# A change to a kernel

A Trainium2 kernel in Tile. Each change is traced through the code before it is run; then its result is given, and at the end why.

## The inputs

From the reference program:

~~~python
D_MODEL = 1024
BATCH = 1
SEQ = 512
DEPTH = 2
N_EVEN = (DEPTH + 1) // 2
N_ODD = DEPTH // 2
EPS = 1e-6
NEG_INF = -1e30
Q_BLOCK = 128
FOX_WIDTH = D_MODEL // 2
FOX_HEAD_DIM = 64
FOX_HEADS = FOX_WIDTH // FOX_HEAD_DIM
SC_WIDTH = D_MODEL - FOX_WIDTH
SC_GROUPS = SC_WIDTH // 64
SC_K = 3
AB_IN = 3 * FOX_WIDTH + FOX_HEADS + 3 * SC_WIDTH
LRU_WIDTH = D_MODEL
LRU_BW = 256
LRU_BLOCKS = LRU_WIDTH // LRU_BW
RG_CONV_K = 4
RG_C = 8.0
RG_MIN_RAD = 0.9
RG_MAX_RAD = 0.999
MEM_LEN = 256
MEM_HEADS = 4
MEM_HEAD_DIM = D_MODEL // MEM_HEADS
D_FF = ((8 * D_MODEL // 3 + 255) // 256) * 256
kernel_name = "fox_shortconv_rglru_sandwich_hybrid"
_drawn_inputs = setup_inputs
def setup_inputs(seed: int = 0) -> dict:
    key = jax.random.key(seed)
    ks = iter(jax.random.split(key, 40))
    dense = lambda shape, fan_in: jax.random.normal(next(ks), shape, jnp.float32) * (fan_in ** -0.5)
    gain = lambda shape: 1.0 + 0.02 * jax.random.normal(next(ks), shape, jnp.float32)
    small = lambda shape: 0.01 * jax.random.normal(next(ks), shape, jnp.float32)
    x = jax.random.normal(next(ks), (BATCH, SEQ, D_MODEL), jnp.float32)
    mem = jax.random.normal(next(ks), (BATCH, MEM_LEN, D_MODEL), jnp.float32)
    rad = jax.random.uniform(next(ks), (N_ODD, LRU_WIDTH), jnp.float32, RG_MIN_RAD, RG_MAX_RAD)
    c_lam = -jnp.log(jnp.expm1(-jnp.log(rad) / RG_C))
    return {
        "x": x,
        "mem": mem,
        "g_mix_pre": gain((DEPTH, D_MODEL)),
        "g_mix_post": gain((DEPTH, D_MODEL)),
        "g_cross_pre": gain((DEPTH, D_MODEL)),
        "g_mem": gain((DEPTH, D_MODEL)),
        "g_cross_post": gain((DEPTH, D_MODEL)),
        "g_ffn_pre": gain((DEPTH, D_MODEL)),
        "g_ffn_post": gain((DEPTH, D_MODEL)),
        "w_xq": dense((DEPTH, D_MODEL, D_MODEL), D_MODEL),
        "w_xkv": dense((DEPTH, D_MODEL, 2 * D_MODEL), D_MODEL),
        "w_xo": dense((DEPTH, D_MODEL, D_MODEL), D_MODEL),
        "w_ffn_gu": dense((DEPTH, D_MODEL, 2 * D_FF), D_MODEL),
        "w_ffn_down": dense((DEPTH, D_FF, D_MODEL), D_FF),
        "ab_w_in": dense((N_EVEN, D_MODEL, AB_IN), D_MODEL),
        "ab_b_f": jax.random.uniform(next(ks), (N_EVEN, FOX_HEADS), jnp.float32, 2.0, 5.0),
        "ab_conv_w": dense((N_EVEN, SC_K, SC_WIDTH), SC_K),
        "ab_w_out": dense((N_EVEN, D_MODEL, D_MODEL), D_MODEL),
        "c_w_in": dense((N_ODD, D_MODEL, 2 * LRU_WIDTH), D_MODEL),
        "c_conv_w": dense((N_ODD, RG_CONV_K, LRU_WIDTH), RG_CONV_K),
        "c_conv_b": small((N_ODD, LRU_WIDTH)),
        "c_w_a": dense((N_ODD, LRU_BLOCKS, LRU_BW, LRU_BW), LRU_BW),
        "c_b_a": small((N_ODD, LRU_BLOCKS, LRU_BW)),
        "c_w_i": dense((N_ODD, LRU_BLOCKS, LRU_BW, LRU_BW), LRU_BW),
        "c_b_i": small((N_ODD, LRU_BLOCKS, LRU_BW)),
        "c_lam": c_lam,
        "c_w_out": dense((N_ODD, LRU_WIDTH, D_MODEL), LRU_WIDTH),
    }
def setup_inputs(seed=0):
    import zlib
    import numpy as np
    out = dict(_drawn_inputs(seed))
    spreads = {}
    factors = {'g_mix_post': 2.845,
     'g_cross_pre': 3.239,
     'g_cross_post': 2.915,
     'g_ffn_pre': 2.957,
     'g_ffn_post': 4.167,
     'c_conv_b': 3.391,
     'c_b_a': 49.107,
     'c_b_i': 24.685}
    for name, (base, spread) in spreads.items():
        noise = np.random.default_rng([zlib.crc32(name.encode()), seed]).standard_normal(out[name].shape)
        drawn = base * np.exp(spread * noise) if base else spread * noise
        out[name] = __import__('jax').numpy.asarray(drawn.astype(out[name].dtype))
    for name, factor in factors.items():
        out[name] = (out[name] * factor).astype(out[name].dtype)
    return out
~~~

## The kernel

This version passes the check below. Parts that the changes do not touch are left out, as marked.

~~~python
from contextlib import ExitStack, nullcontext
import concourse.bass as bass
import concourse.tile as tile
from concourse import mybir
from concourse.masks import make_identity
from concourse._compat import with_exitstack
F32 = mybir.dt.float32
F32R = mybir.dt.float32r
BF16 = mybir.dt.bfloat16
AF = mybir.ActivationFunctionType
ALU = mybir.AluOpType
PE = mybir.EngineType.PE
P = 128
SEQ = 512
D = 1024
KT = D // P
NT = SEQ // P
MEM = 256
FF = 2816
NFF = FF // P
FOXW = 512
TAIL = 8
COPIES = 3
HOOKS = 0, 2
G = 14
SB = 8
GB = 6
WS = 4
MID = 3
WARM = 13
WARM2 = 4
WHI = 4
WLO = 4
EPS = 1e-6
GELU_C = 0.7978845608028654
RG_C = 8.0
@with_exitstack
def trunk_kernel(ctx: ExitStack, tc: tile.TileContext, a: dict, out: bass.AP):
    nc = tc.nc
    ctx.enter_context(tc.manual_schedule(engines={PE}))
    const = ctx.enter_context(tc.tile_pool(name="const", bufs=1))
    xpool = ctx.enter_context(tc.tile_pool(name="xpool", bufs=1))
    gpool = ctx.enter_context(tc.tile_pool(name="gpool", bufs=G))
    wst = ctx.enter_context(tc.tile_pool(name="wst", bufs=WS))
    wlo = ctx.enter_context(tc.tile_pool(name="wlo", bufs=WLO))
    whi = ctx.enter_context(tc.tile_pool(name="whi", bufs=WHI))
    gains = ctx.enter_context(tc.tile_pool(name="gains", bufs=GB))
    sp = ctx.enter_context(tc.tile_pool(name="sp", bufs=SB))
    tiny = ctx.enter_context(tc.tile_pool(name="tiny", bufs=20))
    psA = ctx.enter_context(tc.tile_pool(name="psA", bufs=4, space=bass.MemoryType.PSUM))
    psB = ctx.enter_context(tc.tile_pool(name="psB", bufs=4, space=bass.MemoryType.PSUM))
    dram = ctx.enter_context(tc.tile_pool(name="dram", bufs=1, space=bass.MemoryType.DRAM))
    def bankA():
        return psA.tile([P, 512], F32, tag="A", name="bA")
    def bankB():
        return psB.tile([P, 512], F32, tag="B", name="bB")
    def group(name):
        return gpool.tile([P, 4, 512], F32R, tag="g", name=name)
    def sbuf(name, n=512):
        return sp.tile([P, 516], F32, tag="s", name=name)[:, :n]
    def f(ap):
        return ap.bitcast(F32)
    ident = const.tile([P, P], F32, name="ident")
    make_identity(nc, ident)
    mask = const.tile([P, P], F32, name="mask")
# ... lines 66 to 70 left out
    junk = const.tile([P, 512], BF16, name="junk")
# ... lines 72 to 77 left out
    nhalf = const.tile([P, 1], F32, name="nhalf")
    nc.gpsimd.memset(nhalf, -0.5)
    x = [xpool.tile([P, D], F32, name=f"x{t}", tag=f"x{t}") for t in range(NT)]
    def load_x(t):
        nc.sync.dma_start(out=x[t], in_=a["x"][0, t * P:(t + 1) * P, :])
    def load_gain(ap, engine=nc.scalar):
        gs = []
        for hf in range(2):
            g = gains.tile([P, 512], F32, tag="gain", name="gain")
            engine.dma_start(out=g, in_=ap[hf * 512:(hf + 1) * 512].partition_broadcast(P))
            gs.append(g)
        return gs
    def split_w(st, nk, c):
        hi = whi.tile([P, nk, c], F32R, tag="wh", name="wh")
        lo = wlo.tile([P, nk, c], F32R, tag="wl", name="wl")
        split_out(st, hi, lo)
        return hi, lo
    def load_raw(w, k0, nk, c0, c):
        st = wst.tile([P, nk, c], F32, tag="st", name="st")
        pace(nc.sync.dma_start(
            out=st, in_=w.rearrange("(k p) n -> p k n", p=P)[:, k0:k0 + nk, c0:c0 + c]
        ))
        return st
    def load_w(w, k0, nk, c0, c):
        return split_w(load_raw(w, k0, nk, c0, c), nk, c)
    def load_rows(w, k0, n, c0):
        lo, hi = group("rl"), group("rh")
        for j in range(0, n, 2):
            js = slice(j, j + 2)
            split_out(load_raw(w, k0 + j, 2, c0, 512), hi[:, js, :], lo[:, js, :])
        return hi, lo
# ... lines 109 to 111 left out
    def pace(load):
        loads[0] += 1
        if loads[0] > 0 and loads[0] % (COPIES + 1) and copies:
            with tc.issue_after(load.ins):
                copies.pop(0)()
    def spend(n, behind=None):
        if behind is not None:
            pool[0] = nc.gpsimd.tensor_copy(out=stats("at")[:, 0:1], in_=behind).ins
        for _ in range(min(n, len(adds))):
            with tc.issue_after(pool[0]):
                pool[0] = adds.pop(0)().ins
# ... lines 123 to 136 left out
    bf = const.tile([8, 1], F32, name="bf")
    chan = const.tile([P, P], F32, name="chan")
    def ch(name, i, n=1):
        return chan[:, off[name] + i:off[name] + i + n]
    def log1p(e, w, s):
        nc.vector.tensor_scalar_add(out=w, in0=e, scalar1=2.0)
        nc.vector.reciprocal(out=w, in_=w)
# ... lines 144 to 154 left out
    lamc = const.tile([P, 8], F32, name="lamc")
    lamh = const.tile([P, 8], F32, name="lamh")
    hba = const.tile([P, 16], F32, name="hba")
# ... lines 158 to 163 left out
        ps = bankB()
# ... lines 165 to 177 left out
    def sumsq(src, acc):
        nc.scalar.activation(out=junk, in_=src, func=AF.Square, accum_out=acc)
    def rstd(st):
        nc.vector.tensor_scalar(
            out=st[:, 2:3], in0=st[:, 0:1], scalar1=1.0 / D, scalar2=EPS,
            op0=ALU.mult, op1=ALU.add,
        )
        nc.vector.scalar_tensor_tensor(
            out=st[:, 3:4], in0=st[:, 1:2], scalar=1.0 / D, in1=st[:, 2:3],
            op0=ALU.mult, op1=ALU.add,
        )
        pool[0] = nc.gpsimd.tensor_tensor(out=st[:, 4:5], in0=st[:, 3:4], in1=nhalf, op=ALU.pow).ins
        return st[:, 4:5]
    def stats(name):
        return tiny.tile([P, 8], F32, tag="st", name=name)
    def row_stats(xt, both=False):
        st = stats("pre")
        for hf in range(2):
            src = xt[:, hf * 512:(hf + 1) * 512]
            if both and hf:
                nc.vector.tensor_tensor_reduce(
                    out=sbuf("sq"), in0=src, in1=src, scale=1.0, scalar=0.0, op0=ALU.mult, op1=ALU.add,
                    accum_out=st[:, hf:hf + 1],
                )
            else:
                sumsq(src, st[:, hf:hf + 1])
        return rstd(st)
    def scaled(xt, g, r):
        hs = []
        for hf in range(2):
            h = sbuf("h")
            sl = slice(hf * 512, (hf + 1) * 512)
            nc.vector.scalar_tensor_tensor(
                out=h, in0=xt[:, sl], scalar=r, in1=g[hf], op0=ALU.mult, op1=ALU.mult
            )
            hs.append(h)
        return hs
    def prenorm(xt, g):
        return scaled(xt, g, row_stats(xt))
    class Feat:
        def __init__(self, hi, lo):
            self.hi, self.lo = hi, lo
    def new_hT():
        hi = [group("hTh") for _ in range(2)]
        lo = [group("hTl") for _ in range(2)]
        ft = Feat([hi[k // 4][:, k % 4, :] for k in range(KT)], [lo[k // 4][:, k % 4, :] for k in range(KT)])
        ft.ghi, ft.glo, ft.raw = hi, lo, None
        return ft
    def new_quads():
        ft = Feat(None, None)
        ft.quads = [[group("hTq") for _ in range(2)] for _ in range(2)]
        ft.raw = None
        return ft
    def dst_T(hT, hf, t):
        if hT.hi:
            sl = slice(t * P, (t + 1) * P)
            return hT.ghi[hf][:, :, sl], hT.glo[hf][:, :, sl]
        q, c = hT.quads[hf][t // 2], t % 2 * P
        return q[:, :, c:c + P], q[:, :, 256 + c:256 + c + P]
    def half_T(hT, k, half):
        if hT.hi:
            cols = slice(half * 256, half * 256 + 256)
            return hT.hi[k][:, cols], hT.lo[k][:, cols]
        q = hT.quads[k // 4][half][:, k % 4, :]
        return q[:, 0:256], q[:, 256:512]
    def put_T(hT, t, hs, bank=bankB, halves=(0, 1)):
        for hf in halves:
            ps = bank()
# ... lines 246 to 260 left out
        ps = bankB()
# ... lines 262 to 272 left out
    def mm3(ps, wh, wl, xh, xl, first, last):
        nc.tensor.matmul(out=ps, lhsT=wh, rhs=xh, start=first, stop=False)
        nc.tensor.matmul(out=ps, lhsT=wh, rhs=xl, start=False, stop=False)
        nc.tensor.matmul(out=ps, lhsT=wl, rhs=xh, start=False, stop=last)
    def w_chunk(w, c0):
        return [load_w(w, 4 * kh, 4, c0, 256) for kh in range(2)]
    def ws_steps(w, c0, hT, then):
        ws = w_chunk(w, c0)
        banks = [bankA() for _ in range(2)]
        for kh in range(2):
            wh, wl = ws[kh]
            for m, ps in enumerate(banks):
                for kk in range(4):
                    k = 4 * kh + kk
                    ms = slice(m * P, (m + 1) * P)
                    mm3(ps, wh[:, kk, ms], wl[:, kk, ms], hT.hi[k], hT.lo[k], k == 0, k == KT - 1)
                    yield 1
        then(banks)
    def ws_gemm(w, c0, hT):
        got = []
        for _ in ws_steps(w, c0, hT, got.extend):
            pass
        return got
# ... lines 296 to 298 left out
        def advance():
            nonlocal need, done, alive
            done = 0
            try:
                need = next(side)
            except StopIteration:
                alive = False
# ... lines 306 to 342 left out
    class Winograd:
        def __init__(self, hT):
            self.hT = hT
        def sums(self):
# ... lines 347 to 360 left out
            return steps
        def split_steps(self, src, to):
            return (lambda: nc.scalar.copy(out=to[0], in_=src),
                    lambda: nc.vector.tensor_tensor(out=to[1], in0=src, in1=f(to[0]), op=ALU.subtract))
        def load(self, w, c0):
            raw = f(group("wr")).rearrange("p a (b c) -> p (a b) c", c=256)
            rows = w.rearrange("(k p) n -> p k n", p=P)
            r = raw[:, 0:4, :], raw[:, 4:8, :]
            for kh in range(2):
                pace(nc.sync.dma_start(out=r[kh], in_=rows[:, 4 * kh:4 * kh + 4, c0:c0 + 256]))
            return r
        def prepare(self, r):
# ... lines 373 to 375 left out
            tt = wst.tile([P, 4, 256], F32, tag="st", name="tt")
            def parts_g():
                g = group("wg").rearrange("p a (b c) -> p (a b) c", c=256)
                return g[:, 0:4, :], g[:, 4:8, :]
            def parts_w(n):
                return (whi.tile([P, 4, n], F32R, tag="wh", name="wh"),
                        wlo.tile([P, 4, n], F32R, tag="wl", name="wl"))
# ... lines 383 to 395 left out
        def stream(self, chunks, extra, then, side):
# ... lines 397 to 410 left out
                def do(*names):
                    for s in names:
                        if s in steps:
                            steps[s]()
                def product(ps, a, b):
                    (hi, lo), (wt, ms) = self.parts[a], ws[b]
                    for k in range(4):
                        mm3(ps, wt[0][:, k, ms], wt[1][:, k, ms], hi[:, k, :], lo[:, k, :], k == 0, k == 3)
                    return ps
# ... lines 420 to 448 left out
            tail()
    def split_out(src, hi, lo, scale=None):
        if scale is None:
            nc.scalar.copy(out=hi, in_=src)
            nc.vector.tensor_tensor(out=lo, in0=src, in1=f(hi), op=ALU.subtract)
        else:
            nc.scalar.mul(out=hi, in_=src, mul=scale)
            nc.vector.scalar_tensor_tensor(
                out=lo, in0=src, scalar=scale, in1=f(hi), op0=ALU.mult, op1=ALU.subtract
            )
    class OutProj:
        def __init__(self, w, y, nk, g_post, g_pre, hT, first=bankA, second=bankB, final=False):
            self.w, self.y, self.nk = w, y, nk
            self.gains = g_post, g_pre
            self.hT, self.final = hT, final
            self.first, self.second = first, second
            self.banks = None
            self.tails = {}
            self.gate = None
            self.hs = [None] * NT
        def mm(self, ps, t, wt, kk, k, first, last):
            ts = slice(t * P, (t + 1) * P)
            wh, wl = wt
            yh, yl = self.y.hi[k][:, ts], self.y.lo[k][:, ts]
            nc.tensor.matmul(out=ps, lhsT=yh, rhs=wh[:, kk, :], start=first, stop=False)
            nc.tensor.matmul(out=ps, lhsT=yh, rhs=wl[:, kk, :], start=False, stop=False)
            nc.tensor.matmul(out=ps, lhsT=yl, rhs=wh[:, kk, :], start=False, stop=last)
# ... lines 476 to 495 left out
        def half0(self, ks, first, last):
            for _ in self.half0_steps(ks, first, last):
                pass
        def load_tail(self, k):
            self.tails[k] = load_rows(self.w, k, min(4, self.nk - k), 512)
# ... lines 501 to 538 left out
        def next(self, t, after=()):
            with ExitStack() as order:
                for ins in after:
                    order.enter_context(tc.issue_after(ins))
                self.hs[t] = prenorm(x[t], self.g_pre)
        def transpose(self, t, bank=bankB):
            return put_T(self.hT, t, self.hs[t], bank)
        def hook(self, m):
            if m == HOOKS[0]:
                self.next(NT - 1, self.transpose(2))
            elif m == HOOKS[1]:
                self.transpose(3)
    class DownProj(OutProj):
        NJ = NFF // 2
        NG = (NFF + 3) // 4
        ORDER = (("a11", "b11"), ("a22", "t4"), ("n3", "t3"), ("s2", "t2"), ("n1", "t1"), ("a12", "b21"), ("n4", "b22"))
        RAW = {"b11": (0, 0), "b12": (0, 1), "b21": (1, 0), "b22": (1, 1)}
        A = {"a21": 0, "n3": 0, "a11": 1, "n1": 1, "a22": 2, "s2": 2, "n4": 2, "a12": 3}
        SUMS = {"n3": ("a21", "a11"), "s2": ("a22", "n3"), "n1": ("a11", "s2"), "n4": ("a12", "s2")}
        GROUPS = 0, 1, 2, 4, 3, 5
        KEPT = 4
        def __init__(self, layer, g_post, g_pre, hT, final):
            super().__init__(a["w_ffn_down"][layer], None, NFF, g_post, g_pre, hT, final=final)
            self.sums = {n: dram.tile([self.NJ * P, 512], F32, name=f"{n}_{layer}") for n in ("t1", "t2", "t3", "t4")}
            self.y = dram.tile([P, self.NG, 4, 2, 256], F32, name=f"y_{layer}")
            self.raw, self.parts, self.st, self.wt, self.stg = {}, {}, {}, {}, {}
            self.items = [(pr, i) for pr in self.ORDER for i in self.GROUPS]
            self.follow = self.follow_w = None
            self.hs_ = {}
        def rows(self, name, j0, j1):
            if name in self.RAW:
                t, c = self.RAW[name]
                return self.w.rearrange("(j t p) n -> t p j n", t=2, p=P)[t][:, j0:j1, c * 512:c * 512 + 512]
            return self.sums[name].rearrange("(j p) n -> p j n", p=P)[:, j0:j1, :]
        def plan(self):
            for js in ((0, 2), (2, 4), (4, 6), (6, 8), (8, self.NJ)):
                for to, frm, add in (("t3", "b12", "b22"), ("t2", "b11", "t3"), ("t4", "b21", "t2"), ("t1", "b11", "b12")):
                    copies.append(lambda to=to, frm=frm, js=js: nc.sync.dma_start(
                        out=self.rows(to, *js), in_=self.rows(frm, *js)))
                    adds.append(lambda to=to, add=add, js=js: nc.gpsimd.dma_start(
                        out=self.rows(to, *js), in_=self.rows(add, *js), accum_op=ALU.add))
        def raw_group(self, i):
            if i not in self.raw:
                self.raw[i] = f(group("yb"))
            return self.raw[i]
        def y_rows(self, jp):
            if jp >= self.NJ - 2:
                j = jp % 2 * 256
                v = self.raw_group(jp // 2)[:, :, j:j + 256].rearrange("p (m h) c -> p m h c", h=2)
            else:
                v = self.stg[jp] = wst.tile([P, 2, 2, 256], F32, tag="st", name="yr")
            return [v[:, m] for m in range(2)]
        def put_y(self, jp):
            if jp in self.stg:
                pool[0] = nc.gpsimd.dma_start(out=self.y[:, jp // 2, :, jp % 2, :],
                                              in_=self.stg[jp].rearrange("p m h c -> p (m h) c")).ins
                if jp:
                    spend(1)
        def load_y(self, i):
            if i == (self.NJ - 2) // 2:
                nc.gpsimd.dma_start(out=self.raw_group(i)[:, :, 0:256], in_=self.y[:, i, :, 0, :])
            else:
                nc.gpsimd.dma_start(out=self.raw_group(i), in_=self.y[:, i].rearrange("p o j c -> p o (j c)"))
        def width(self, i):
            return 256 * min(2, self.NJ - 2 * i)
        def operand(self, name, i):
            return self.raw[i][:, self.A[name], 0:self.width(i)]
        def sub(self, o, n):
            x_, y_ = self.SUMS[o]
            i = self.GROUPS[n]
            nc.vector.tensor_tensor(
                out=self.operand(o, i), in0=self.operand(x_, i), in1=self.operand(y_, i), op=ALU.subtract)
        def a_parts(self, u):
            (name, _), i = self.items[u]
            if u % 2 == 0:
                self.parts[u // 2] = group("ya")
            g, n = self.parts[u // 2], self.width(i)
            return self.operand(name, i), g[:, u % 2 * 2, 0:n], g[:, u % 2 * 2 + 1, 0:n]
        def hi_a(self, u):
            src, hi, _ = self.a_parts(u)
            nc.scalar.copy(out=hi, in_=src)
            self.hs_[u] = src, hi
        def lo_a(self, u):
            g = self.parts[u // 2]
            src, hi = self.hs_[u]
            nc.vector.tensor_tensor(out=g[:, u % 2 * 2 + 1, 0:src.shape[-1]], in0=src, in1=f(hi), op=ALU.subtract)
        def load_b(self, s):
            (_, name), i = self.items[s]
            j0, j1 = 2 * i, min(2 * i + 2, self.NJ)
            self.st[s] = wst.tile([P, j1 - j0, 512], F32, tag="st", name="st")
            nc.sync.dma_start(out=self.st[s], in_=self.rows(name, j0, j1))
        def hi_b(self, s):
# ... lines 631 to 635 left out
            if keep >= 0:
                if keep % 2 == 0:
                    self.kept = group("rh"), group("rl")
                self.wt[s] = [g[:, keep % 2 * 2:keep % 2 * 2 + n, :] for g in self.kept]
            else:
                self.wt[s] = [pool.tile([P, n, 512], F32R, tag=tag, name=tag) for pool, tag in ((whi, "wh"), (wlo, "wl"))]
            nc.scalar.copy(out=self.wt[s][0], in_=self.st[s])
        def lo_b(self, s):
            if s < len(self.items):
                hi, lo = self.wt[s]
                nc.vector.tensor_tensor(out=lo, in0=self.st[s], in1=f(hi), op=ALU.subtract)
        def hi_f(self, n):
            w, c0s = self.follow_w
            if n == 0:
                self.follow = [[None, None] for _ in c0s]
            c, kh = n // 2, n % 2
            st = load_raw(w, 4 * kh, 4, c0s[c], 256)
            hi = whi.tile([P, 4, 256], F32R, tag="wh", name="wh")
            lo = wlo.tile([P, 4, 256], F32R, tag="wl", name="wl")
            self.follow[c][kh] = hi, lo
            self.fst = getattr(self, "fst", []) + [st]
            nc.scalar.copy(out=hi, in_=st)
        def lo_f(self, n):
            hi, lo = self.follow[n // 2][n % 2]
            nc.vector.tensor_tensor(out=lo, in0=self.fst[n], in1=f(hi), op=ALU.subtract)
        def mms(self, s, ts, banks):
            (_, _), i = self.items[s]
            wh, wl = self.wt[s]
# ... lines 664 to 666 left out
            for jj in range(n):
                for t in ts:
                    cs = slice(jj * 256 + t * P, jj * 256 + t * P + P)
                    yh, yl = g[:, s % 2 * 2, cs], g[:, s % 2 * 2 + 1, cs]
                    nc.tensor.matmul(out=banks[t], lhsT=yh, rhs=wh[:, jj, :], start=first and jj == 0, stop=False)
                    nc.tensor.matmul(out=banks[t], lhsT=yh, rhs=wl[:, jj, :], start=False, stop=False)
                    nc.tensor.matmul(out=banks[t], lhsT=yl, rhs=wh[:, jj, :], start=False, stop=last and jj == n - 1)
        def square(self, t, hf, src):
            if t not in self.sq:
                self.sq[t] = stats("post")
            sumsq(src, self.sq[t][:, hf:hf + 1])
        def gain(self, hf, c, to=None):
            nc.vector.tensor_tensor(out=c if to is None else to, in0=c, in1=self.g_post[hf], op=ALU.mult)
        def root(self, t):
            self.r[t] = rstd(self.sq[t])
        def first_half(self, t):
            st = self.sq[t]
            nc.vector.tensor_scalar(out=st[:, 2:3], in0=st[:, 0:1], scalar1=1.0 / D, scalar2=EPS, op0=ALU.mult, op1=ALU.add)
        def last_root(self, t):
            st = self.sq[t]
            nc.scalar.activation(out=st[:, 3:4], in_=st[:, 1:2], func=AF.Sqrt, scale=1.0 / D, bias=st[:, 2:3])
            nc.vector.reciprocal(out=st[:, 4:5], in_=st[:, 3:4])
            self.r[t] = st[:, 4:5]
        def add(self, t, c):
            r = self.r[t]
            for hf in range(2):
                xs = x[t][:, hf * 512:(hf + 1) * 512]
                nc.vector.scalar_tensor_tensor(out=xs, in0=c[hf], scalar=r, in1=xs, op0=ALU.mult, op1=ALU.add)
                if self.final:
                    engine = nc.gpsimd if t < 2 else nc.scalar if (t, hf) == (3, 1) else nc.sync
                    engine.dma_start(out=out[0, t * P:(t + 1) * P, hf * 512:(hf + 1) * 512], in_=xs)
        def square_x(self, t):
            self.sq[t] = stats("pre")
            for hf in range(2):
                sumsq(x[t][:, hf * 512:(hf + 1) * 512], self.sq[t][:, hf:hf + 1])
        def scale(self, t):
            self.hs[t] = scaled(x[t], self.g_pre, self.r[t])
        def scale_raw(self, t):
            self.hs[t] = [sbuf("h") for _ in range(2)]
            for hf, h in enumerate(self.hs[t]):
                nc.scalar.mul(out=h, in_=x[t][:, hf * 512:(hf + 1) * 512], mul=self.r[t])
        def run(self):
            N, M, KEPT = self.NG, len(self.items), self.KEPT
# ... lines 710 to 713 left out
            self.sq, self.r = {}, {}
            g1, g2 = f(group("c1")), f(group("c2"))
            p1, q, v, c21 = ([g[:, 2 * h + t, :] for t in range(2)] for g in (g1, g2) for h in range(2))
            bk = {}
            at = {g: [] for g in range(M + 1)}
            def do(g, *fns):
                at[g].extend(fns)
            made = 3
            for g in range(M):
                if g + 2 <= M - KEPT:
                    do(g, lambda g=g: self.lo_b(g + 2))
                if g + 3 <= M - KEPT:
                    do(g, lambda g=g: self.hi_b(g + 3))
                for u in range(made, min(made + (2 if g < 2 else 1), M)):
                    do(g, lambda u=u: self.lo_a(u))
                    if u + 1 < M:
# ... lines 730 to 734 left out
            for n, (g, h) in enumerate(((36, 36), (36, 37), (37, 37))):
                do(g, lambda n=n: self.hi_b(M - 3 + n))
                do(h, lambda n=n: self.lo_b(M - 3 + n))
            do(N, lambda: [nc.scalar.copy(out=p1[t], in_=bk[0][t]) for t in range(2)])
            do(4 * N, lambda: [tt(q[t], bk[3][t], p1[t], ALU.subtract) for t in range(2)])
            do(4 * N + 1, lambda: [tt(v[t], bk[2][t], q[t], ALU.add) for t in range(2)])
# ... lines 741 to 759 left out
            if not self.final:
                do(6 * N + 1, lambda: self.lo_f(1))
            banks_of = bankB, bankB, bankA, bankA, bankB, bankA, bankB
            for g in range(M - KEPT + 1):
                p = g // N
# ... lines 765 to 775 left out
            def total(t):
                tt(q[t], bk[6][t], q[t], ALU.add)
                self.square(2 + t, 1, q[t])
# ... lines 779 to 785 left out
            if not more:
                self.first_half(3)
                nc.scalar.activation(out=junk[:, 0:1], in_=self.sq[3][:, 2:3], func=AF.Sqrt)
            if more:
                self.pairs(2, 3)
# ... lines 791 to 809 left out
            if more:
                self.square_x(3)
                self.scale(2)
                self.root(3)
        def pairs(self, *js):
            for j in js:
                put_T_pair(self.hT, self.hs, j, "gp")
        def hook(self, m):
            if m == 2:
                put_T(self.hT, 2, self.hs[2], halves=(0,))
                self.scale(3)
                put_T(self.hT, 2, self.hs[2], halves=(1,))
            elif m == 3:
                put_T(self.hT, 3, self.hs[3], halves=(1,))
        def mid(self, m):
            if m == 3:
                put_T(self.hT, 3, self.hs[3], halves=(0,))
    memT = dram.tile([P, KT, MEM], F32, name="memT")
    def memory_rows():
        mg = group("mem")
        for t in range(2):
            st = stats("mem")
            mt = [f(mg)[:, 2 * t + hf, :] for hf in range(2)]
            for hf in range(2):
                nc.sync.dma_start(
                    out=mt[hf], in_=a["mem"][0, t * P:(t + 1) * P, hf * 512:(hf + 1) * 512]
                )
                sumsq(mt[hf], st[:, hf:hf + 1])
            r = rstd(st)
            for hf in range(2):
                nc.vector.tensor_scalar_mul(out=mt[hf], in0=mt[hf], scalar1=r)
        return mg
    def memory_T(layer, bank):
        raw = f(group("mTr")).rearrange("p a (b c) -> p (a b) c", c=MEM)
        vm = [group("mT") for _ in range(2)]
        vhl = [vm[k // 4][:, k % 4, :] for k in range(KT)]
        if layer:
            nc.sync.dma_start(out=raw, in_=memT)
        else:
            mg = memory_rows()
        def turn(t):
            for hf in range(2):
                ps = bank()
                for j in range(4):
                    nc.tensor.transpose(
                        out=ps[:, j * P:(j + 1) * P], in_=f(mg)[:, 2 * t + hf, j * P:(j + 1) * P], identity=ident
                    )
                nc.scalar.copy(out=raw[:, hf * 4:hf * 4 + 4, t * P:(t + 1) * P], in_=ps.rearrange("p (k c) -> p k c", k=4))
        def parts(ks):
            for k in ks:
                g = ch("gm", 8 * layer + k)
                hi, lo = vhl[k][:, 0:MEM], vhl[k][:, MEM:]
                nc.scalar.mul(out=hi, in_=raw[:, k, :], mul=g)
                nc.vector.scalar_tensor_tensor(
                    out=lo, in0=raw[:, k, :], scalar=g, in1=f(hi), op0=ALU.mult, op1=ALU.subtract
                )
        def last():
            turn(1)
            nc.gpsimd.dma_start(out=memT, in_=raw)
            parts(range(KT))
        if layer:
            return vhl, (lambda: parts(range(4)), lambda: parts(range(4, KT)))
        return vhl, (lambda: turn(0), last)
    def memory_kv(layer, vhl, between):
        w = a["w_xkv"][layer]
        kh_, kl_ = group("kh"), group("kl")
        kh = kh_.rearrange("p a (b c) -> p (a b) c", c=MEM)
        kl = kl_.rearrange("p a (b c) -> p (a b) c", c=MEM)
        for c in range(4):
            ws = w_chunk(w, c * 256)
            s = sbuf("ks")
            for m in range(2):
                ps = bankA()
                ms = slice(m * P, (m + 1) * P)
                for k in range(KT):
                    wh, wl = ws[k // 4]
                    nc.tensor.matmul(out=ps, lhsT=wh[:, k % 4, ms], rhs=vhl[k], start=k == 0, stop=False)
                    nc.tensor.matmul(out=ps[:, 0:MEM], lhsT=wl[:, k % 4, ms], rhs=vhl[k][:, 0:MEM], start=False, stop=k == KT - 1)
                sm = s[:, m * MEM:(m + 1) * MEM]
                nc.scalar.copy(out=sm, in_=ps[:, MEM:])
                nc.vector.tensor_tensor(out=sm, in0=ps[:, 0:MEM], in1=sm, op=ALU.add)
            split_out(s, kh_[:, c, :], kl_[:, c, :])
        between()
        vh, vl = group("vh"), group("vl")
        for nh in range(2):
            banks = [bankA() for _ in range(2)]
            for k2 in range(0, KT, 2):
                wh, wl = load_w(w, k2, 2, D + nh * 512, 512)
                for kk in range(2):
                    k = k2 + kk
                    for j in range(2):
                        ts = slice(j * P, (j + 1) * P)
                        mh, ml = vhl[k][:, 0:MEM][:, ts], vhl[k][:, MEM:][:, ts]
                        nc.tensor.matmul(out=banks[j], lhsT=mh, rhs=wh[:, kk, :], start=k == 0, stop=False)
                        nc.tensor.matmul(out=banks[j], lhsT=mh, rhs=wl[:, kk, :], start=False, stop=False)
                        nc.tensor.matmul(out=banks[j], lhsT=ml, rhs=wh[:, kk, :], start=False, stop=k == KT - 1)
            for j in range(2):
                split_out(banks[j], vh[:, 2 * j + nh, :], vl[:, 2 * j + nh, :])
        return kh, kl, vh, vl
    def cross(layer, hT, kv, proj, hTf):
        kh, kl, vh, vl = kv
        wq = a["w_xq"][layer]
        scale = -1.0 / 16.0
        o = Feat([None] * KT, [None] * KT)
        qs, ps_, pts = {}, {}, {}
        def q_head(h):
            banks = ws_gemm(wq, h * 256, hT)
            q = group("q")
            for m in range(2):
                split_out(banks[m], q[:, m, :], q[:, 2 + m, :], scale)
            qs[h] = q
            spend(3, f(q)[:, 3, 511:512])
        def scores(h):
            q = qs[h]
            pt = f(group("p")).rearrange("p a (b c) -> p (a b) c", c=MEM)
            for i2 in range(2):
                ps = bankB().rearrange("p (i c) -> p i c", c=MEM)
                for i in range(2):
                    ts = slice((2 * i2 + i) * P, (2 * i2 + i + 1) * P)
                    for m in range(2):
                        k = 2 * h + m
                        qh, ql = q[:, m, ts], q[:, 2 + m, ts]
                        nc.tensor.matmul(out=ps[:, i, :], lhsT=qh, rhs=kh[:, k, :], start=m == 0, stop=False)
                        nc.tensor.matmul(out=ps[:, i, :], lhsT=qh, rhs=kl[:, k, :], start=False, stop=False)
                        nc.tensor.matmul(out=ps[:, i, :], lhsT=ql, rhs=kh[:, k, :], start=False, stop=m == 1)
                st = stats("sm")
                nc.vector.tensor_reduce(out=st[:, 0:2], in_=ps, op=ALU.min, axis=mybir.AxisListType.X)
                for i in range(2):
                    pi = pt[:, 2 * i2 + i, :]
                    nc.scalar.activation(
                        out=pi, in_=ps[:, i, :], func=AF.Exp, scale=-1.0, bias=st[:, i:i + 1],
                        accum_out=st[:, 2 + i:3 + i],
                    )
                nc.vector.reciprocal(out=st[:, 4:6], in_=st[:, 2:4])
                for i in range(2):
                    pi = pt[:, 2 * i2 + i, :]
                    nc.vector.tensor_scalar_mul(out=pi, in0=pi, scalar1=st[:, 4 + i:5 + i])
            ps_[h] = pt
        def transposes(h):
            pT = group("pT")
            for j in range(2):
                ps = bankB()
                for i in range(NT):
                    nc.tensor.transpose(
                        out=ps[:, i * P:(i + 1) * P], in_=ps_[h][:, i, j * P:(j + 1) * P], identity=ident
                    )
                split_out(ps, pT[:, j, :], pT[:, 2 + j, :])
            pts[h] = pT
        def av(h):
            og = group("o")
            for m in range(2):
                ps = bankB()
                c0 = h * 256 + m * P
                for j in range(2):
                    cs = slice(c0 % 512, c0 % 512 + P)
                    mm3(ps, vh[:, 2 * j + c0 // 512, cs], vl[:, 2 * j + c0 // 512, cs],
                        pts[h][:, j, :], pts[h][:, 2 + j, :], j == 0, j == 1)
                split_out(ps, og[:, m, :], og[:, 2 + m, :])
                o.hi[2 * h + m], o.lo[2 * h + m] = og[:, m, :], og[:, 2 + m, :]
        q_head(0)
        q_head(1)
        scores(0)
        q_head(2)
        transposes(0)
        scores(1)
        av(0)
        q_head(3)
        transposes(1)
        scores(2)
        av(1)
        scores(3)
        proj.y = o
        transposes(2)
        proj.half0((0,), True, False)
        av(2)
        proj.half0((2,), False, False)
        transposes(3)
        proj.half0((4,), False, False)
        av(3)
        proj.half0((6,), False, True)
        hTf.raw = [f(group("raw")) for _ in range(2)]
        proj.half1()
    def ffn(layer, hT, prev, proj):
        w = a["w_ffn_gu"][layer]
        def act(jp, s, ub):
            ym = proj.y_rows(jp)
            for m in range(2):
                nc.vector.tensor_tensor(out=ym[m], in0=pair(s[m]), in1=pair(ub[m]), op=ALU.mult)
            proj.put_y(jp)
        def pair(ap):
            return ap.rearrange("p (h c) -> p h c", c=256)
        def chunks(jp):
            s, y_ = [], []
            def gate(m, sl, ps, sb, op):
                if not s:
                    s.extend(sbuf("sw") for _ in range(2))
                nc.vector.tensor_tensor(out=s[m][:, sl], in0=ps, in1=sb, op=op)
                if sl.start == 0:
                    nc.scalar.activation(out=s[m], in_=s[m], func=AF.Silu)
            def up(m, sl, ps, sb, op):
                if not y_:
                    y_.extend(proj.y_rows(jp))
                hs = slice(sl.start // 256, sl.stop // 256)
                nc.vector.tensor_tensor(out=y_[m][:, hs], in0=pair(ps), in1=pair(sb), op=op)
                mult = lambda: nc.vector.tensor_tensor(out=y_[m], in0=y_[m], in1=pair(s[m]), op=ALU.mult)
                if m == 1:
                    mult()
                    proj.put_y(jp)
                return mult if sl.start == 0 else None
            return [(w, jp * 256, bankB, gate), (w, FF + jp * 256, bankA, up)]
        def side(left):
            if left == 1:
                proj.load_y(0)
            if left:
                return {}
            for i in (1, 2, 4, 3):
                proj.load_y(i)
            return {"a": lambda: (proj.hi_b(0), proj.hi_a(0), proj.hi_b(1), proj.lo_b(0), proj.lo_a(0)),
                    "c": lambda: (proj.hi_a(1), proj.hi_b(2), proj.lo_b(1), proj.lo_a(1)),
                    "d": lambda: (proj.hi_a(2), proj.lo_a(2), proj.hi_a(3))}
        gb, ub = ws_gemm_split([w_chunk(w, c0) for c0 in (0, FF)], hT, prev.hook)
        with tc.manual_schedule(engines={mybir.EngineType.Activation, mybir.EngineType.DVE, mybir.EngineType.Pool}):
            first = [sbuf("sw") for _ in range(2)]
            silu = lambda m: lambda: nc.scalar.activation(out=first[m], in_=gb[m], func=AF.Silu)
            Winograd(hT).stream([c for jp in range(1, NFF // 2) for c in chunks(jp)],
                                {"act0": silu(0), "act1": silu(1)}, lambda: act(0, first, ub), side)
            proj.run()
    def fox(proj):
        w = a["ab_w_in"][0]
        H = 8
        hT = new_hT()
        vg = [group("v") for _ in range(2)]
        vhl = [vg[t // 2].rearrange("p a b -> p (a b)")[:, (t % 2) * 1024:(t % 2) * 1024 + 1024] for t in range(NT)]
        banks = [bankA() for _ in range(NT)]
        wv = {}
        warm = banks[NT - 1]
        def warm_up(n):
            for _ in range(n):
                nc.tensor.transpose(out=warm[:, 0:P], in_=ident, identity=ident)
        warm_up(WARM)
        passes = {t: 0 for t in range(NT)}
        def mm_v(k0, t, which="hxw"):
            ts = slice(t * P, (t + 1) * P)
            wh, wl = wv[k0]
            for c in which:
                for kk in range(2):
                    k = k0 + kk
                    passes[t] += 1
                    nc.tensor.matmul(
                        out=banks[t], lhsT=(hT.lo if c == "x" else hT.hi)[k][:, ts],
                        rhs=(wl if c == "w" else wh)[:, kk, :], start=passes[t] == 1, stop=passes[t] == 3 * KT
                    )
            if passes[t] == 3 * KT:
                dst = vhl[t].rearrange("p (m s d) -> p m s d", s=4, d=64)
                src = banks[t].rearrange("p (m s d) -> p m s d", s=2, d=64)
                split_out(src, dst[:, :, 0::3, :], dst[:, :, 1:3, :])
        with tc.manual_schedule(engines={PE, mybir.EngineType.Activation, mybir.EngineType.DVE}):
            load_x(0)
            for hf in range(2):
                nc.sync.dma_start(out=grow[32 * hf:32 * hf + 1], in_=a["g_mix_pre"][0:1, hf * 512:hf * 512 + 512])
            raw = {}
            for k0 in range(0, KT, 2):
                raw[k0] = load_raw(w, k0, 2, 2 * FOXW, 512)
                if k0 == 2:
# ... lines 1074 to 1076 left out
            def whi_v(k0):
                hi = whi.tile([P, 2, 512], F32R, tag="wh", name="wh")
                lo = wlo.tile([P, 2, 512], F32R, tag="wl", name="wl")
                wv[k0] = hi, lo
                nc.scalar.copy(out=hi, in_=raw[k0])
            def wlo_v(k0):
                nc.vector.tensor_tensor(out=wv[k0][1], in0=raw[k0], in1=f(wv[k0][0]), op=ALU.subtract)
            nc.scalar.activation(out=junk[:, 0:1], in_=nhalf, func=AF.Square)
            g = bankB(), bankB()
            for hf in range(2):
                nc.tensor.matmul(out=g[hf], lhsT=pick[:, hf * P:hf * P + P], rhs=grow, start=True, stop=True)
# ... lines 1088 to 1120 left out
            mm_v(6, 1)
            for k0 in range(0, KT - 2, 2):
                mm_v(k0, 2)
            put_T(hT, 3, hs)
            mm_v(KT - 2, 2)
            for k0 in range(0, KT, 2):
                mm_v(k0, 3)
        loads[0] = 0
        setup_chan()
        st = load_raw(w, 0, KT, 3 * FOXW, 32)
        wf = whi.tile([P, KT, 64], F32R, tag="wh", name="wf")
        split_out(st, wf[:, :, 0:32], wf[:, :, 32:64])
        ps = bankA()
        for k in range(KT):
            nc.tensor.matmul(out=ps[0:64], lhsT=wf[:, k, :], rhs=hT.hi[k], start=k == 0, stop=False)
            nc.tensor.matmul(out=ps[0:64], lhsT=wf[:, k, :], rhs=hT.lo[k], start=False, stop=k == KT - 1)
        z, e, t1, t2 = (sbuf(n)[0:H] for n in ("z", "e", "t1", "t2"))
        proj.gate = nc.scalar.copy(out=e, in_=ps[32:32 + H]).ins
        nc.vector.scalar_tensor_tensor(
            out=z, in0=ps[0:H], scalar=bf, in1=e, op0=ALU.add, op1=ALU.add
        )
        nc.scalar.activation(out=e, in_=z, func=AF.Abs)
        nc.scalar.activation(out=e, in_=e, func=AF.Exp, scale=-1.0)
        log1p(e, t1, t2)
        nc.vector.scalar_tensor_tensor(
            out=z, in0=z, scalar=0.0, in1=e, op0=ALU.min, op1=ALU.subtract
        )
        nc.vector.memset(t1, 1.0)
# ... lines 1149 to 1151 left out
        cum = dram.tile([H, SEQ], F32, name="cum")
        nc.gpsimd.dma_start(out=cum, in_=e)
        y = Feat([None] * KT, [None] * KT)
        yg, qk, cs = {}, {}, {}
        done = set()
        TO = [(0, 0), (1, 0), (2, 0), (1, 384)]
        def y_group(m):
            if m not in yg:
                yg[m] = group("y")
                y.hi[m], y.lo[m] = yg[m][:, 0, :], yg[m][:, 1, :]
                y.hi[4 + m], y.lo[4 + m] = yg[m][:, 2, :], yg[m][:, 3, :]
            return yg[m]
        def qk_pairs(m0):
            def put_q(banks):
                for i in range(2):
                    qk[m0 + i] = group("qk")
                    split_out(banks[i], qk[m0 + i][:, 0, :], qk[m0 + i][:, 1, :], -0.125)
            def put_k(banks):
                for i in range(2):
                    split_out(banks[i], qk[m0 + i][:, 2, :], qk[m0 + i][:, 3, :])
                    done.add(("qk", m0 + i))
            yield from ws_steps(w, m0 * P, hT, put_q)
            yield from ws_steps(w, FOXW + m0 * P, hT, put_k)
        def attention(m, ahead=0):
            g = qk[m]
            cb, ag = [], []
            for s in range(2):
                c = sbuf("cb")
                nc.gpsimd.dma_start(out=c, in_=cum[2 * m + s].partition_broadcast(P))
                cb.append(c)
                ag.append(group("pT"))
            pg, p1, gb = f(group("p")), sbuf("p1"), group("pT2")
            pt = [(pg[:, 2 * s, 384:512], p1[:, 256 * s:256 * s + 256], pg[:, 2 * s, 0:384], pg[:, 2 * s + 1, :])
                  for s in range(2)]
            yield ahead
            for blocks, steps in (((3, 2), 6), ((1, 0), 7)):
                bks = {}
                for i in blocks:
                    n = max(256, (i + 1) * P)
                    bks[i] = bk = [bankB(), bankB()]
                    ts = slice(i * P, (i + 1) * P)
                    for part, (qi, ki) in enumerate(((0, 2), (0, 3), (1, 2))):
                        for s in range(2):
                            rs = slice(64 * s, 64 * s + 64)
                            nc.tensor.matmul(out=bk[s][:, 0:n], lhsT=g[rs, qi, ts], rhs=g[rs, ki, 0:n],
                                             start=part == 0, stop=part == 2)
                for i in blocks:
# ... lines 1199 to 1248 left out
            def put_c(banks):
                for i in range(2):
                    cs[m0 + i] = sbuf("cs")
                    nc.scalar.copy(out=cs[m0 + i], in_=banks[i])
# ... lines 1253 to 1266 left out
            def put_b(banks):
                for i in range(2):
                    c = cs[m0 + i]
                    nc.vector.tensor_tensor(out=c, in0=c, in1=banks[i], op=ALU.mult)
                    gy = y_group(m0 + i)
                    split_out(c, gy[:, 2, :], gy[:, 3, :])
# ... lines 1273 to 1275 left out
        def main():
            yield from conv(0)
            yield from qk_pairs(2)
            yield from conv(2)
            yield from proj.half0_steps((4, 6), True, False)
            yield lambda: ("y", 1) in done
            yield from proj.half0_steps((0,), False, False)
            yield lambda: ("y", 3) in done
            yield from proj.half0_steps((2,), False, True)
        def side():
            yield 6
            for m in range(4):
                while ("qk", m) not in done:
                    yield 1
                yield from attention(m, 0 if m else 10)
        for _ in qk_pairs(0):
# ... lines 1292 to 1294 left out
    def rglru(hT, prev, proj):
        w = a["c_w_in"][0]
        U, PU, Q = {}, {}, {}
# ... lines 1298 to 1313 left out
        def gates(n):
            st = wst.tile([P, 4, 256], F32, tag="st", name="st")
# ... lines 1316 to 1391 left out
        def rest():
            for t in (2, 3):
                pm.transpose(t)
        kv = memory_kv(layer, vhl, rest)
# ... lines 1396 to 1402 left out
_INS = ['x', 'mem', 'g_mix_pre', 'g_mix_post', 'g_cross_pre', 'g_mem', 'g_cross_post', 'g_ffn_pre', 'g_ffn_post', 'w_xq', 'w_xkv', 'w_xo', 'w_ffn_gu', 'w_ffn_down', 'ab_w_in', 'ab_b_f', 'ab_conv_w', 'ab_w_out', 'c_w_in', 'c_conv_w', 'c_conv_b', 'c_w_a', 'c_b_a', 'c_w_i', 'c_b_i', 'c_lam', 'c_w_out']
def kernel(**inputs):
# ... lines 1405 to 1409 left out
    for name in _INS:
        v = _np.ascontiguousarray(inputs[name])
        arrays[f"in_{name}_dram"] = v
        args[name] = nc.dram_tensor(
            f"in_{name}_dram", v.shape, mybir.dt.from_np(v.dtype), kind="ExternalInput"
        ).ap()
    out = nc.dram_tensor("out_0_dram", (1, SEQ, D), F32, kind="ExternalOutput").ap()
# ... lines 1417 to 1421 left out
~~~

## The check

Each version is built for the chip and then run in the instruction-level simulator with its race detector on. The run must end, and the outputs must be finite and agree with the reference within bounds. A version can fail by a data race, a semaphore race, a deadlock, NaN or inf, wrong values, a read of memory that it has not written, or a refusal by the build. The simulator fills memory that was never written with NaN and refuses most reads of bytes that still belong to an earlier tile. Tile gives a tile its slot at its first write; tiles of one tag take their slots in the order in which the code first writes them, while other ready work may be reordered; a deadlock over slots is found when the kernel is built. The race detector takes semaphore waits and drains, with what follows from them, as order. Queue order serves between TensorE's matmuls and transposes, except in the row-tile case below; on another engine it does not order a compute instruction's write after an earlier compute instruction's read, whatever the distance. It also counts as data races, when nothing orders them, two engines on one PSUM bank and 32-partition quadrant, reads included; two matmuls from different row tiles of one tiling mode into one bank and quadrant; and two Pool instructions in which different Q7 cores both read or both write the same 16 partitions, the cores being counted from each operand's start partition. A wait on an engine's compute instruction covers its earlier compute instructions. Most reads of SBUF or PSUM bytes last written under another tensor's name are refused, padding included.

## Change 1, to the kernel above

~~~diff
--- before.py
+++ after.py
@@ -872,9 +872,8 @@
         return vhl, (lambda: turn(0), last)
     def memory_kv(layer, vhl, between):
         w = a["w_xkv"][layer]
-        kh_, kl_ = group("kh"), group("kl")
-        kh = kh_.rearrange("p a (b c) -> p (a b) c", c=MEM)
-        kl = kl_.rearrange("p a (b c) -> p (a b) c", c=MEM)
+        kg = [group("k") for _ in range(2)]
+        khl = [kg[k // 4][:, k % 4, :] for k in range(KT)]
         for c in range(4):
             ws = w_chunk(w, c * 256)
             s = sbuf("ks")
@@ -888,7 +887,8 @@
                 sm = s[:, m * MEM:(m + 1) * MEM]
                 nc.scalar.copy(out=sm, in_=ps[:, MEM:])
                 nc.vector.tensor_tensor(out=sm, in0=ps[:, 0:MEM], in1=sm, op=ALU.add)
-            split_out(s, kh_[:, c, :], kl_[:, c, :])
+            to = kg[c // 2][:, c % 2 * 2:c % 2 * 2 + 2, :]
+            split_out(s.rearrange("p (m c) -> p m c", c=MEM), to[:, :, 0:MEM], to[:, :, MEM:])
         between()
         vh, vl = group("vh"), group("vl")
         for nh in range(2):
@@ -905,9 +905,9 @@
                         nc.tensor.matmul(out=banks[j], lhsT=ml, rhs=wh[:, kk, :], start=False, stop=k == KT - 1)
             for j in range(2):
                 split_out(banks[j], vh[:, 2 * j + nh, :], vl[:, 2 * j + nh, :])
-        return kh, kl, vh, vl
+        return khl, vh, vl
     def cross(layer, hT, kv, proj, hTf):
-        kh, kl, vh, vl = kv
+        khl, vh, vl = kv
         wq = a["w_xq"][layer]
         scale = -1.0 / 16.0
         o = Feat([None] * KT, [None] * KT)
@@ -922,28 +922,24 @@
         def scores(h):
             q = qs[h]
             pt = f(group("p")).rearrange("p a (b c) -> p (a b) c", c=MEM)
-            for i2 in range(2):
-                ps = bankB().rearrange("p (i c) -> p i c", c=MEM)
-                for i in range(2):
-                    ts = slice((2 * i2 + i) * P, (2 * i2 + i + 1) * P)
-                    for m in range(2):
-                        k = 2 * h + m
-                        qh, ql = q[:, m, ts], q[:, 2 + m, ts]
-                        nc.tensor.matmul(out=ps[:, i, :], lhsT=qh, rhs=kh[:, k, :], start=m == 0, stop=False)
-                        nc.tensor.matmul(out=ps[:, i, :], lhsT=qh, rhs=kl[:, k, :], start=False, stop=False)
-                        nc.tensor.matmul(out=ps[:, i, :], lhsT=ql, rhs=kh[:, k, :], start=False, stop=m == 1)
+            for i in range(NT):
+                ps = bankB()
+                ts = slice(i * P, (i + 1) * P)
+                for m in range(2):
+                    k = 2 * h + m
+                    nc.tensor.matmul(out=ps, lhsT=q[:, m, ts], rhs=khl[k], start=m == 0, stop=False)
+                    nc.tensor.matmul(out=ps[:, 0:MEM], lhsT=q[:, 2 + m, ts], rhs=khl[k][:, 0:MEM], start=False, stop=m == 1)
                 st = stats("sm")
-                nc.vector.tensor_reduce(out=st[:, 0:2], in_=ps, op=ALU.min, axis=mybir.AxisListType.X)
-                for i in range(2):
-                    pi = pt[:, 2 * i2 + i, :]
-                    nc.scalar.activation(
-                        out=pi, in_=ps[:, i, :], func=AF.Exp, scale=-1.0, bias=st[:, i:i + 1],
-                        accum_out=st[:, 2 + i:3 + i],
-                    )
-                nc.vector.reciprocal(out=st[:, 4:6], in_=st[:, 2:4])
-                for i in range(2):
-                    pi = pt[:, 2 * i2 + i, :]
-                    nc.vector.tensor_scalar_mul(out=pi, in0=pi, scalar1=st[:, 4 + i:5 + i])
+                pi = pt[:, i, :]
+                nc.vector.tensor_tensor_reduce(
+                    out=pi, in0=ps[:, 0:MEM], in1=ps[:, MEM:], scale=1.0, scalar=3.0e38,
+                    op0=ALU.add, op1=ALU.min, accum_out=st[:, 0:1],
+                )
+                nc.scalar.activation(
+                    out=pi, in_=pi, func=AF.Exp, scale=-1.0, bias=st[:, 0:1], accum_out=st[:, 1:2],
+                )
+                nc.vector.reciprocal(out=st[:, 2:3], in_=st[:, 1:2])
+                nc.vector.tensor_scalar_mul(out=pi, in0=pi, scalar1=st[:, 2:3])
             ps_[h] = pt
         def transposes(h):
             pT = group("pT")
~~~

### Trace

1. The diff, in order.
 - `memory_kv` head: `kh_`, `kl_` (two `gpool` tiles, tag "g") become `kg`, two tiles of the same tag. `khl[k]` is a [128, 512] view.
 - `memory_kv` split: `split_out` now writes `to[:, :, 0:MEM]` and `to[:, :, MEM:]`.
 - Return and unpack: four values become three.
 - `scores` matmuls: two banks B per head, each holding two row blocks, become four banks, one per row block. Three matmuls per m become two, one of 512 columns and one of 256.
 - `scores` softmax: `tensor_reduce` over PSUM goes. A `tensor_tensor_reduce` takes its place, reading two parts of `ps` and writing `pi` and `st[:, 0:1]`. Exp then works in place on `pi`. `stats("sm")` goes from two tiles to four per head.

2. Does the new key layout agree between writer and reader? The writer at c uses group c//2 and rows c%2*2 to c%2*2+1.
 - c=0 gives group 0, rows 0 and 1, which are k=0 and 1.
 - c=1 gives group 0, rows 2 and 3, which are k=2 and 3.
 - c=3 gives group 1, rows 2 and 3, which are k=6 and 7.
 The reader `kg[k // 4][:, k % 4, :]` finds k=6 at group 1, row 2. They agree.

3. Do the shapes in `split_out` match? `s` is [128, 512] and rearranges to [128, 2, 256], with m·256 columns as `sm` laid them. Both destinations are [128, 2, 256], in rows 512 elements long. The scalar copy writes hi as F32R. The vector subtract reads `s` and `f(hi)`, both in SBUF and both starting at partition 0. Every byte of both groups is written by c=3, before any `scores` reads it, so no unwritten key bytes are read.

4. Do the slots change order harmfully? `kh_` and `kl_` both had their first write at c=0. Now `kg[0]` is first written at c=0 and `kg[1]` at c=2. No other tag "g" tile is allocated inside that loop: `w_chunk` uses "st", "wh" and "wl", and `s` uses "s". The count stays at two of the 14 slots: `kg[0]` lives until `scores(1)` and `kg[1]` until the last `scores`. `vh` and `vl` come after `between()` as before. Nothing here adds pressure.

5. Does anything still use `kh` or `kl`? In `cross` the only uses were in the replaced lines, and `vh` and `vl` are unpacked in their places. This closes for the printed lines; the caller around `kv = memory_kv(layer, vhl, rest)` passes the tuple through and is partly left out.

6. Is the PSUM accumulation sound? For i=0 and m=0, the first matmul has start=True over the 512 columns. It clears the bank's bits and writes qh·kh to columns 0:256 and qh·kl to 256:512. The second adds ql·kh to 0:256. For m=1, both matmuls add with start=False. There is now only one start per bank, at its first matmul. Each output is 512 fp32, exactly one 2 KiB bank. The last matmul over columns 256:512 carries stop=False, but the Trainium skill's PSUM page gives `last_mm` no observable effect on hardware, so on a chip the data is complete. The sum of the two halves is qh·kh + ql·kh + qh·kl, the old three terms. The arithmetic intended is unchanged.

7. Do four banks B per head deadlock? `psB` has four slots. Each bank's only readers are the two inputs of the one vector instruction, after which it is released. The matmuls of i=0 need nothing from a later bank. `transposes` and `av` take theirs afterwards in code order. No bank is held across another's wait. `tiny` has 20 slots and four short-lived tiles per head fit.

8. Is the new reduction right as an operation? op0 is add, op1 is min, and the seed is 3.0e38, finite in fp32 and above any score. `accum_out` therefore gives the row minimum of the negated scaled scores. Exp with scale −1 and bias equal to that minimum gives arguments at most 0, so no overflow. Its sum is at least 1, so the reciprocal is finite. The in-place Exp on `pi` reads and writes the same addresses in one instruction, and the vector write before it and the multiply after it are dependences that Tile tracks. `pt` row i is fully written before `transposes`.

9. Are the operands of that reduction legal for VectorE? It has `in0=ps[:, 0:MEM], in1=ps[:, MEM:]`, and `ps` is `bankB()`, a tile of `psB` in `bass.MemoryType.PSUM`. Both tensor inputs are therefore in PSUM. The PSUM page of the Trainium skill allows a VectorE instruction at most one tensor input from PSUM. Given two, the chip reads the second as zeros without an error. The exceptions are pointer scalars and the match-value pairs, and `tensor_tensor_reduce` with two streams is neither. The instruction is issued 4 row blocks × 4 heads = 16 times per layer, always in this form.

10. Does any surrounding line move one half to SBUF first? In `memory_kv`, with the same two-half layout, `nc.scalar.copy(out=sm, in_=ps[:, MEM:])` precedes an add with `in0=ps[:, 0:MEM], in1=sm`. In `scores` no such copy stands between the matmuls and the reduction. The old `tensor_reduce` had a single PSUM input and Exp read PSUM alone. So the violation is introduced here and nothing guards it.

11. What form would the failure take? The operand memories are known when the instruction is built, so a check of the build can refuse it. The Trainium skill does not say whether the builder makes that check. If it were let through with the chip's behaviour, the qh·kl term would vanish. `kl` is only the residue of the F32R rounding, so the outputs would be finite but slightly less precise, and exceeding the bounds would be uncertain. A simulator that reads both inputs as written would give correct values.

12. Weighing. The key layout, accumulation, slots and softmax all close. One place stands open: the vector reduction with two PSUM tensor inputs, broken on every schedule and met at build, before any value exists. A refusal by the build is the likeliest first failure. Wrong values from a zeroed second input come next, and a pass remains possible only if neither builder nor simulator enforces the rule.

Verdict before the run: the build refuses it (chance of passing: 13 in 100).

### Result

The version was refused by the build.

~~~text
AssertionError: custom_op TENSOR_TENSOR_REDUCE_ADD_MIN: in0 and in1 are both PSUM; copy one to SBUF first
  line 1414, in kernel: trunk_kernel(tc, args, out)
  line 1394, in trunk_kernel: cross(layer, hTc, kv, pc, hTf)
  line 967, in cross: scores(0)
  line 934, in scores: nc.vector.tensor_tensor_reduce(
~~~

## Trying a fix

Step 9 found it: the assertion names `in0` and `in1` of the reduction issued at line 934, reached from `scores(0)` at line 967. A repair can put `ps[:, MEM:]` into SBUF first; `pi` has that shape and is about to be overwritten.

~~~diff
--- before.py
+++ after.py
@@ -932,6 +932,7 @@
                 st = stats("sm")
                 pi = pt[:, i, :]
+                nc.scalar.copy(out=pi, in_=ps[:, MEM:])
                 nc.vector.tensor_tensor_reduce(
-                    out=pi, in0=ps[:, 0:MEM], in1=ps[:, MEM:], scale=1.0, scalar=3.0e38,
+                    out=pi, in0=ps[:, 0:MEM], in1=pi, scale=1.0, scalar=3.0e38,
                     op0=ALU.add, op1=ALU.min, accum_out=st[:, 0:1],
                 )
~~~

The reduction keeps one PSUM input, and its wait for the copy into `pi` also separates the two engines' reads of the bank. No tile is added, so slot counts stay. `memory_kv` already uses this copy and an in-place add on the same bank layout. The remaining risk is the reduction itself, whose output overlaps `in1` exactly and whose min accumulator has a 3.0e38 seed. Both look sound element by element. Chance of passing: 88 in 100.

The patched version passed the check.

The run confirms that, with one PSUM input left, the version builds and its values stay within bounds, including the in-place sum and the min seeded with 3.0e38; the patched version was not run on a chip. The patch cures the fault: the second half is really moved to SBUF. It keeps the whole change and gives up only the reduction's direct read of that half, adding one ScalarE copy per row block. The printed code shows no other place to mend.

## Why change 1 failed

The PSUM page of the Trainium skill decides the case: a VectorE instruction may take at most one tensor input from PSUM. The replaced code kept within it, because the matmuls summed all three products into the same 256 columns and `tensor_reduce` read only that sum. The change leaves the `kl` product in the other half of the bank, so the two halves had to be added outside TensorE.

On a chip. The build refuses this version, so no program exists and nothing reaches a chip.

The trace in hindsight. The forecast was right. Step 9 decided it by tracing both inputs to `bankB()` and naming the rule; step 10 confirmed that no copy intervened. The recounts hold: two groups for the keys, four banks and four `stats` tiles per head, 16 reductions per layer. Step 10 is false in "Exp read PSUM alone": the old Exp also took `bias=st[:, i:i + 1]` from SBUF, which does not touch the finding. Step 6 is loose in "Each output is 512 fp32": the `ql` matmuls write only the 256 columns of `ps[:, 0:MEM]`, which still lie in the one bank. Step 11 left open whether the builder checks the rule; the message settles that it does. Step 12 is false in "a pass remains possible only if neither builder nor simulator enforces the rule": by step 11, a run that reads the second input as zeros might still have stayed within the bounds. Steps 2 to 8 found the layout, accumulation, slots and softmax sound, and the patched version, which keeps them, passed. Step 7's count of readers holds for the failing version; in the patched version ScalarE reads each bank too, ahead of the reduction. Step 5 leaned on a caller that is partly left out; the call to `cross` in the message shows the `kv` tuple passed through.

To carry over. When a change gives a VectorE instruction two tensor inputs, the match-value pairs apart, trace each to its pool: at most one may be in PSUM, whether the two share a bank or not, and the other needs a copy to SBUF first. Pointer scalars do not count.
